# A change to a kernel

A Trainium2 kernel in raw Bass. Each change is traced through the code before it is run; then its result is given, and at the end why.

## The inputs

From the reference program:

~~~python
D_MODEL = 1024
BATCH = 1
SEQ = 1024
DEPTH = 2
HEAD_DIM = 64
A_HEADS = D_MODEL // 4 // HEAD_DIM
A_WIDTH = A_HEADS * HEAD_DIM
B_HEADS = D_MODEL // 2 // (2 * HEAD_DIM)
B_QK = B_HEADS * 2 * HEAD_DIM
B_V = B_HEADS * 2 * HEAD_DIM
C_WIDTH = D_MODEL // 4
MIX_WIDTH = A_WIDTH + B_V + C_WIDTH
IN_COLS = 3 * A_WIDTH + 2 * B_QK + B_V + 3 * C_WIDTH
SPLITS = (A_WIDTH, 2 * A_WIDTH, 3 * A_WIDTH,
          3 * A_WIDTH + B_QK, 3 * A_WIDTH + 2 * B_QK, 3 * A_WIDTH + 2 * B_QK + B_V,
          3 * A_WIDTH + 2 * B_QK + B_V + C_WIDTH, 3 * A_WIDTH + 2 * B_QK + B_V + 2 * C_WIDTH)
DILATED_PATTERNS = ((128, 1), (512, 4), (2048, 16))
Q_BLOCK = 128
CONV_WIDTH = 3
D_FF = ((8 * D_MODEL // 3 + 127) // 128) * 128
ROPE_THETA = 500000.0
ROPE_FRACTION = 4
NORM_EPS = 1e-6
SUBLN_EPS = 1e-5
kernel_name = "hybrid_dilated_diffattn_shortconv_block"
_drawn_inputs = setup_inputs
def setup_inputs(seed: int = 0) -> dict:
    key = jax.random.key(seed)
    ks = jax.random.split(key, 16)
    def nrm(k, shape, scale):
        return jax.random.normal(k, shape, jnp.float32) * scale
    return {
        "x": nrm(ks[0], (BATCH, SEQ, D_MODEL), 1.0),
        "positions": jnp.tile(jnp.arange(SEQ, dtype=jnp.int32)[None, :], (BATCH, 1)),
        "norm_mix_g": 1.0 + nrm(ks[1], (DEPTH, D_MODEL), 0.05),
        "w_in": nrm(ks[2], (DEPTH, D_MODEL, IN_COLS), D_MODEL ** -0.5),
        "lambda_q1": nrm(ks[3], (DEPTH, HEAD_DIM), 0.1),
        "lambda_k1": nrm(ks[4], (DEPTH, HEAD_DIM), 0.1),
        "lambda_q2": nrm(ks[5], (DEPTH, HEAD_DIM), 0.1),
        "lambda_k2": nrm(ks[6], (DEPTH, HEAD_DIM), 0.1),
        "subln_g": 1.0 + nrm(ks[7], (DEPTH, 2 * HEAD_DIM), 0.05),
        "conv_mix_w": nrm(ks[8], (DEPTH, CONV_WIDTH, C_WIDTH), CONV_WIDTH ** -0.5),
        "w_out": nrm(ks[9], (DEPTH, MIX_WIDTH, D_MODEL), MIX_WIDTH ** -0.5),
        "norm_ffn_g": 1.0 + nrm(ks[10], (DEPTH, D_MODEL), 0.05),
        "w_up": nrm(ks[11], (DEPTH, D_MODEL, 2 * D_FF), D_MODEL ** -0.5),
        "conv_ffn_w": nrm(ks[12], (DEPTH, CONV_WIDTH, D_FF), CONV_WIDTH ** -0.5),
        "w_down": nrm(ks[13], (DEPTH, D_FF, D_MODEL), D_FF ** -0.5),
        "final_g": 1.0 + nrm(ks[14], (D_MODEL,), 0.05),
    }
def setup_inputs(seed=0):
    import zlib
    import numpy as np
    out = dict(_drawn_inputs(seed))
    spreads = {}
    factors = {}
    for name, (base, spread) in spreads.items():
        noise = np.random.default_rng([zlib.crc32(name.encode()), seed]).standard_normal(out[name].shape)
        drawn = base * np.exp(spread * noise) if base else spread * noise
        out[name] = __import__('jax').numpy.asarray(drawn.astype(out[name].dtype))
    for name, factor in factors.items():
        out[name] = (out[name] * factor).astype(out[name].dtype)
    return out
~~~

## The kernel

This version passes the check below. Parts that the changes do not touch are left out, as marked.

~~~python
import math
from contextlib import ExitStack
import numpy as np
import concourse.bass as bass
import concourse.mybir as mybir
P = 128
D_MODEL = 1024
SEQ = 1024
DEPTH = 2
HEAD_DIM = 64
A_UNITS = D_MODEL // 4 // P
B_UNITS = D_MODEL // 2 // P
# ... lines 13 to 15 left out
KT = D_MODEL // P
QB = SEQ // P
HALF = 512
# ... lines 19 to 32 left out
W_SLOTS = 2
PAIRS = F_TILES // 2
ADDS = (PAIRS - 1) * KT + 2 * KT
# ... lines 36 to 46 stand in the diff
W_BLOCKS = 2 * W_SLOTS
ROUNDED_BY_POOL = PRODUCTS + W_BLOCKS
F_SLOTS = 4
# ... lines 50 to 53 left out
V_SUBLN_SCALED = V_NEG_LAM + 1
LAY = V_SUBLN_SCALED + 1
V_FFN_G, V_NEXT_G = LAY, LAY + KT
# ... lines 57 to 79 left out
FINAL = ATTENDING - 1
EARLY, OPENED = (0, 1, 2), (3, 4)
LATE = (5, 6, 7)
LATE_ORDER = ((5, 0), (6, 0), (7, 0), (7, 1), (6, 1), (5, 1))
NARROW = "narrow"
OUT_TILES = EARLY + OPENED + (NARROW,) + LATE + (LATE[0],)
OUT_ORDER = OPENED + EARLY + LATE
# ... lines 87 to 89 left out
ATTENTION_TILES = len(PROJECTIONS) + len(OUT_TILES)
# ... lines 91 to 108 left out
def weight_plan():
    plan = []
    for layer in range(DEPTH):
# ... lines 112 to 128 left out
def weight_blocks():
    blocks, products, downs = [], 0, 0
# ... lines 131 to 140 left out
class Seen:
    def __init__(self):
        self.count = {}
    def __call__(self, semaphore, n=1):
        self.count[semaphore] = self.count.get(semaphore, 0) + n
        return self.count[semaphore]
def build(nc, x_t, positions, stream, vectors, first_g, rope, identity, causal, dilation, out_t):
# ... lines 148 to 151 left out
    plan, used_by_halves, blocks_used = weight_plan(), halves_used(), weight_blocks()
    blocks_of_layer = len(blocks_used)
    ctx = ExitStack()
    with ctx:
        def sbuf(name, shape, dtype=f32):
            return ctx.enter_context(nc.sbuf_tensor(name, shape, dtype))
        def sem(name):
            return ctx.enter_context(nc.semaphore(name))
# ... lines 160 to 166 left out
        q_next, k_next = sbuf("q_next", [P, SEQ]), sbuf("k_next", [P, SEQ])
        q_split, k_twice = shared(("q_split", [P, 2, SEQ], f32r), ("k_twice", [P, 2, SEQ], f32r))
        x_first, = shared(("x_first", [P, 2, KT // 2, HALF], f32))
# ... lines 170 to 175 left out
        _, x_second = shared(("below_second", [P, 6, KT // 2, 2, HALF], f32), ("x_second", [P, 2, KT // 2, HALF], f32))
# ... lines 177 to 179 left out
        x_blocks = {}
        for name in ("B22", "T3", "T2", "T4", "B11", "B21", "T1"):
            x_blocks[name] = (sbuf(name + "_hi", [P, KT // 2, HALF], f32r), sbuf(name + "_lo", [P, KT // 2, HALF], f32r))
        more_stage = sbuf("more_stage", [P, F_SLOTS - W_SLOTS, D_MODEL])
        eye, ones = sbuf("eye", [P, P]), sbuf("ones", [P, P])
# ... lines 185 to 189 left out
        total, share = total_share[:, 0, :, :], total_share[:, 1, :, :]
        head_sums = sbuf("head_sums", [P, 2, QB])
        factor = sbuf("factor", [P, 2])
# ... lines 193 to 200 stand in the diff
        shuffled, gated_x, gated_b = h[:, 5, :], h[:, 4, :], h[:, 5, :]
        turn_by = heads[:, 5, 0:2]
        lam, lam_exp = heads[:, 6, 0:2 * DEPTH], heads[:, 7, 0:2 * DEPTH]
        place, angle, turns = (heads[:, n, :] for n in range(2, 5))
        sine, cosine = heads[:, 0, :], heads[:, 1, :]
        squares = ((q_next[:, :], k_next[:, :], v_next[:, :], v_cur[:, :, :].rearrange("p b d -> p (b d)"),
                    padded[:, PAD:], prob[:, 0, 1, :], prob[:, 1, 0, :], prob[:, 1, 1, :]),
                   (q_next[:, :], k_next[:, :], heads[:, :, :].rearrange("p b d -> p (b d)"), rstd_all[:, :],
                    x_squares[:, :], more_x_squares[:, :], padded[:, PAD:]))
        final_heads = v_next[:, :].rearrange("p (b d) -> p b d", d=P)
        diagonal = squares[0][0]
        turned_groups = (padded[:, PAD:PAD + HALF], padded[:, PAD + HALF:])
        low, high = slice(0, HEAD_DIM), slice(HEAD_DIM, P)
        halves_of_t = (slice(0, HALF), slice(HALF, SEQ))
        def bank(b, n=1):
            return ps[:, b:b + n, :].rearrange("p b t -> p (b t)")
        PROJ, SCORE, TURNED, HEAD = 0, 2, 6, 7
        DOWN = SCORE + 2
        SPARE = SCORE + 2
# ... lines 220 to 225 stand in the diff
        def groups(i, dilated):
            return [(j, b, min(4, i + 1 - b)) for j in ((1, 0) if dilated else (0,)) for b in range(0, i + 1, 4)]
        def half_added(layer, m, t):
# ... lines 229 to 233 left out
        def gain_of(layer, column, m):
            return vec[:, layer, column + m:column + m + 1]
        stage_full = [sem(f"stage_full{s}") for s in range(F_SLOTS)]
        stage_free = sem("stage_free")
# ... lines 238 to 249 left out
        half_done, evac_done = sem("half_done"), sem("evac_done")
        down_done, add_done = sem("down_done"), sem("add_done")
        block_raw, block_hi, block_ready = sem("block_raw"), sem("block_hi"), sem("block_ready")
# ... lines 253 to 258 stand in the diff
        zeros_ready = sem("zeros_ready")
        diag_ready, spread_done, rstd_ready = sem("diag_ready"), sem("spread_done"), sem("rstd_ready")
        next_ready, hi_kept, cur_ready = sem("next_ready"), sem("hi_kept"), sem("cur_ready")
# ... lines 262 to 280 left out
        def made(layer, x, k):
            return layer * len(MADE) + MADE.index((x, k)) + 1
        def rounded(layer, x, k):
            return layer * len(ROUNDED) + ROUNDED.index((x, k)) + 1
        def rested(layer, x, k):
            return layer * len(RESTED) + RESTED.index((x, k)) + 1
        def raw(x, k):
            return x_raw[x][:, k, :] if x in x_raw else bank(CHAIN[k])
# ... lines 289 to 318 left out
        def _(sp):
            last_in = {}
            def load(n):
                layer, kind, which, s = plan[n]
                base, place = layer * LAYER_TILES, stages[s]
                if s in last_in:
                    sp.wait_ge(stage_free, last_in[s] + 1)
# ... lines 326 to 334 left out
                else:
                    columns = slice(which * P, (which + 1) * P)
                    rows = place.rearrange("p (u n) -> p u n", n=P)
# ... lines 338 to 347 left out
            def load_h(layer):
                for n, m in enumerate(MIX_ORDER + (FINAL,)):
# ... lines 350 to 356 left out
                    rows = slice(m * P, (m + 1) * P)
                    sp.dma_start(h[:, m, :], (saved_h if layer else x_t)[rows, :]).then_inc(h_back[m], 16)
            def load_x(t, m):
                rows = x_t[m * P:(m + 2) * P, halves_of_t[t]].rearrange("(k p) t -> p k t", p=P)
                sp.dma_start(h[:, m:m + 2, halves_of_t[t]], rows).then_inc(x_in[t][m // 2], 16)
            def load_tables(layer):
# ... lines 363 to 365 left out
                sp.wait_ge(stage_free, layer * len(plan) // DEPTH)
# ... lines 367 to 403 left out
        def _(pool):
            seen = Seen()
            tile, block_at = [0], [0]
            def split():
                layer, kind, _, s = plan[tile[0]]
                n = tile[0] - layer * (len(plan) // DEPTH)
                tile[0] += 1
                wide = slice(0, P * len(EARLY) if kind == NARROW else D_MODEL)
                pool.wait_ge(stage_full[s], seen(stage_full[s], 32 if kind == "out" else 16))
                if n >= W_SLOTS:
                    ahead = n - W_SLOTS if n < ATTENTION_TILES - 1 else n - 1
                    pool.wait_ge(half_done, layer * LAYER_HALVES + used_by_halves[ahead])
                elif layer:
# ... lines 417 to 419 left out
                pool.tensor_tensor(w_lo[:, s, wide], stage[:, s, wide], w_hi[:, s, wide].bitcast(f32), ALU.subtract)\
                    .then_inc(pool_seq, 1)
# ... lines 422 to 430 stand in the diff
                pool.tensor_tensor(out, a, b, op).then_inc(pool_seq, 1)
                pool.wait_ge(pool_seq, seen(pool_seq))
            def round_block(raw):
# ... lines 434 to 438 left out
                pool.tensor_copy(block_of(w_hi, block_at[0]), raw).then_inc(pool_seq, 1)
                pool.wait_ge(pool_seq, seen(pool_seq))
            def rest_of_block(raw):
# ... lines 442 to 445 left out
                pool.tensor_tensor(block_of(w_lo, n), raw, block_of(w_hi, n).bitcast(f32), ALU.subtract)\
                    .then_inc(pool_seq, 1)
                pool.wait_ge(pool_seq, seen(pool_seq))
                pool.sem_inc(block_ready, 1)
# ... lines 450 to 485 stand in the diff
                if rounded:
                    whole_block(a11)
                    whole_block(a22)
                else:
                    pool.sem_inc(block_raw, 2)
                    rest_of_block(a11)
                    rest_of_block(a22)
                combine(s1, a21, a22, ALU.add)
                if not rounded:
                    pool.sem_inc(block_raw, 1)
                combine(s3, a11, a21, ALU.subtract)
                combine(s2, s1, a11, ALU.subtract)
                if rounded:
                    whole_block(s1)
                    whole_block(s2)
                    pool.sem_inc(block_raw, 2)
                else:
                    pool.sem_inc(block_raw, 3)
# ... lines 504 to 508 left out
                pool.sem_inc(block_raw, 1)
                rest_of_block(s4)
                pool.sem_inc(stage_free, 2)
            def down_weights():
                tiles = staged(), staged()
                pool.sem_inc(block_raw, 4)
# ... lines 515 to 517 left out
                pool.sem_inc(stage_free, 2)
            def add_squares(rows, parts, m, other):
                combine(rows[m][:, parts], rows[m][:, parts], rows[other][:, parts], ALU.add)
            def sum_ffn(layer):
                rows = squares[1]
# ... lines 523 to 529 left out
                pool.sem_inc(pairs_ready, 1)
            def sum_last(t):
# ... lines 532 to 536 left out
                pool.sem_inc(pairs_ready, 1)
            def split_mix(layer, m):
# ... lines 539 to 545 left out
                pool.tensor_tensor(lo, h[:, m, :], hi.bitcast(f32), ALU.subtract).then_inc(mix_by_pool, 1)
# ... lines 547 to 552 left out
            for layer in range(DEPTH):
# ... lines 554 to 560 left out
                pool.wait_ge(half_done, layer * LAYER_HALVES + PROJECTED)
                for m in SPLIT_BY_POOL[1:]:
                    split_mix(layer, m)
# ... lines 564 to 569 stand in the diff
                        down_weights()
# ... lines 571 to 577 stand in the diff
        def _(pe):
            seen = Seen()
            tile, half, turned, block_at = [0], [0], [0], [0]
# ... lines 581 to 614 left out
            def out_rows(n, t, b, units, start, stop, between={}):
                s = slot_of(n)
                for u in units:
                    if u in between:
                        between[u]()
                    hi, lo = mixed[u]
                    ended = three_pass(bank(b), s, slice(u * P, (u + 1) * P), hi[:, halves_of_t[t]],
                                       lo[:, halves_of_t[t]], start and u == units[0], stop and u == units[-1])
                return ended
            def block_pass(out, n, w, hi, lo, start, stop):
                columns = slice(w * P, (w + 1) * P)
# ... lines 626 to 636 stand in the diff
                            pe.wait_ge(t1_lo_ready, fresh * KT // 2 + k + 1)
                        else:
                            pe.wait_ge(b_lo_ready, rested(fresh, x, k))
                    ended = block_pass(bank(b), n, k, hi[:, k, :], lo[:, k, :], k == 0, k == KT // 2 - 1)
# ... lines 641 to 664 stand in the diff
                    if x == "T3":
                        pe.wait_ge(first_kept, layer * F_TILES + f + 1)
                    elif x in earlier:
                        pe.wait_ge(combined, before + earlier[x])
                    product(x, b)
            def down(layer, pair):
                blocks = [next_block() for _ in range(4)]
                for m in range(KT):
                    if m % (KT // 2) == 0:
                        here = blocks[m // (KT // 2) * 2:][:2]
# ... lines 675 to 677 left out
                    if pair == 0 and m < 2:
                        pe.wait_ge(combined, PRODUCTS * (layer * F_TILES + 1))
# ... lines 680 to 687 left out
            def last_down(layer):
                blocks = [next_block() for _ in range(4)]
# ... lines 690 to 692 left out
                pe.wait_ge(block_ready, blocks[3] + 1)
                pe.wait_ge(mix_ready, (layer + 1) * F_TILES - 1)
                pe.wait_ge(add_done, half_added(layer, 0, 0) - 1)
                for f in range(2):
                    if f:
                        pe.wait_ge(mix_ready, (layer + 1) * F_TILES)
                    for m, b in enumerate(ROW_BANKS):
                        if f == 0 and b in ADDED_UP:
                            pe.wait_ge(combined, PRODUCTS * ((layer + 1) * F_TILES - 1) + ADDED_UP[b])
# ... lines 702 to 704 left out
                last = layer == DEPTH - 1
# ... lines 706 to 728 left out
            def sum_last_rows(layer):
                pe.wait_ge(partial_ready, seen(partial_ready))
                pe.wait_ge(squares_ready[1], KT * (2 * layer + 2))
                rows = [squares[1][p] for p in (0, OUT_ORDER.index(LATE_ORDER[4][0]), OUT_ORDER.index(LATE_ORDER[5][0]))]
                for b in range(QB // 2):
                    for row in rows:
                        ended = pe.matmul(ps[:, NORM[1], b:b + 1], row[:, HALF + b * P:HALF + (b + 1) * P], ones[:, 0:1],
                                          start=row is rows[0], stop=row is rows[-1])
                ended.then_inc(sum_done, 1)
            def spread(t):
                pe.wait_ge(diag_ready, seen(diag_ready))
                pe.matmul(bank(NORM[t]), ones[:, :], diagonal[:, halves_of_t[t]], start=True, stop=True)\
                  .then_inc(spread_done, 1)
# ... lines 742 to 797 left out
            def turn_group(g, i, dilated, layer, u, n):
                j, b0, blocks = groups(i, dilated)[n]
# ... lines 800 to 810 left out
            def attend_group(g, i, dilated, layer, u, n):
                j, b0, blocks = groups(i, dilated)[n]
# ... lines 813 to 909 left out
            def out_projection(layer):
# ... lines 911 to 935 left out
                between = {(7, 1): {4: lambda: sum_squares(0)}, (6, 1): {2: lambda: spread(0)}}
# ... lines 937 to 946 left out
            pe.matmul(ps[:, HEAD, 0:2 * DEPTH], ones[:, :], lam[:, :], start=True, stop=True).then_inc(lam_summed, 1)
# ... lines 948 to 964 left out
        def _(act):
# ... lines 966 to 972 left out
            def keep_rstd(norm, t):
                act.wait_ge(spread_done, 2 * norm + t + 1)
                act.activation(rstd_all[:, halves_of_t[t]], bank(NORM[t]), ACT.Copy).then_inc(rstd_ready, 1)
# ... lines 976 to 982 left out
            def keep_first_product(layer, f):
                if f:
                    act.wait_ge(value_ready, layer * F_TILES + f)
                act.wait_ge(product_done, PRODUCTS * (layer * F_TILES + f) + 1)
                out = q_next[:, 0:HALF] if f else padded[:, PAD:PAD + HALF]
                act.activation(out, bank(STEADY[0][2]), ACT.Copy).then_inc(first_kept, 1)
            def prepare_ffn(layer):
# ... lines 990 to 994 left out
                def square_late(n):
                    m, t = LATE_ORDER[n]
# ... lines 997 to 1018 stand in the diff
                        act.wait_ge(add_done, half_added(layer, m, t))
                        if layer < DEPTH - 1:
                            head_tile(m, t, gain_of(layer, V_NEXT_G, m))
# ... lines 1022 to 1026 left out
            def keep_turned(g, i, dilated, n):
                size = groups(i, dilated)[n][2] * P
                act.wait_ge(turned_done, turned[0] + 1)
                act.activation(turned_groups[turned[0] % 2][:, 0:size], ps[:, TURNED, 0:size], ACT.Copy)\
                   .then_inc(turned_out, 1)
                turned[0] += 1
            def keep_v():
                act.wait_ge(v_turned, seen(v_turned))
                flat = v_cur[:, :, :].rearrange("p b d -> p (b d)")
                for t in range(2):
                    act.activation(flat[:, halves_of_t[t]], bank(IDLE[t]), ACT.Copy).then_inc(v_kept, 1)
            def keep_mix(layer, u):
                act.wait_ge(heads_turned, seen(heads_turned))
                by = 1.0 if u < A_UNITS else gain_of(layer, V_SUBLN_SCALED, 0)
# ... lines 1041 to 1050 left out
            def keep_first(layer):
                part = halves_of_t[0]
                act.wait_ge(first_rotated, 2 * layer + 1)
                act.activation(q_split[low, 0, part], q_next[low, part], ACT.Copy).then_inc(first_hi_kept, 1)
                act.activation(q_split[high, 1, part], q_next[high, part], ACT.Copy).then_inc(first_hi_kept, 1)
                act.wait_ge(first_rotated, 2 * layer + 2)
                act.activation(k_twice[high, 0, part], k_next[low, part], ACT.Copy).then_inc(first_hi_kept, 1)
                act.activation(k_twice[low, 1, part], k_next[high, part], ACT.Copy).then_inc(first_hi_kept, 1)
            def keep_q(attended, part=slice(0, SEQ)):
# ... lines 1060 to 1062 left out
                act.activation(q_split[low, 0, part], q_next[low, part], ACT.Copy).then_inc(hi_kept, 1)
                act.activation(q_split[high, 1, part], q_next[high, part], ACT.Copy).then_inc(hi_kept, 1)
            def cross_k(attended, part=slice(0, SEQ)):
                act.wait_ge(next_ready, 2 * attended + 2)
                act.activation(k_twice[high, 0, part], k_next[low, part], ACT.Copy).then_inc(hi_kept, 1)
                act.activation(k_twice[low, 1, part], k_next[high, part], ACT.Copy).then_inc(hi_kept, 1)
# ... lines 1069 to 1074 left out
            def keep_head(g, i, u):
# ... lines 1076 to 1078 left out
                if dilated:
                    for j in range(2):
                        act.activation(heads[:, i, HEAD_DIM * j:HEAD_DIM * (j + 1)],
                                       ps[:, HEAD, HEAD_DIM * j:HEAD_DIM * (j + 1)], ACT.Copy,
                                       scale=share[:, g % 2, j:j + 1]).then_inc(head_out, 1)
                else:
                    act.activation(heads[:, i, :], ps[:, HEAD, 0:P], ACT.Copy, scale=share[:, g % 2, 0:1])\
                       .then_inc(head_out, 1)
                    act.activation(ps[:, HEAD, P:2 * P], ps[:, HEAD, 0:P], ACT.Square,
                                   scale=share[:, g % 2, 0:1], accum_out=head_sums[:, u // FINAL, i:i + 1]).then_inc(head_out, 1)
            def split_second_channel(layer):
                act.wait_ge(half_done, layer * LAYER_HALVES + PROJECTED)
                act.wait_ge(conv_done, (layer + 1) * C_UNITS)
                act.activation(x_hi[:, C1, :], h[:, C1, :], ACT.Copy).then_inc(mix_hi_done, 1)
# ... lines 1093 to 1122 left out
            def conv_center(out, tap):
                act.wait_ge(gate_ready, seen(gate_ready))
                act.activation(out, padded[:, PAD:], ACT.Copy, scale=tap).then_inc(gate_used, 1)
            def round_blocks(count):
                for _ in range(count):
# ... lines 1128 to 1132 left out
                    act.activation(block_of(w_hi, at), raw_block(layer, n), ACT.Copy).then_inc(block_hi, 1)
# ... lines 1134 to 1184 left out
            for layer in range(DEPTH):
# ... lines 1186 to 1189 left out
                ahead = None
                for what, n in feed_forward():
# ... lines 1192 to 1198 left out
                    ahead = what
                prepare_next(layer)
        @block.vector
        def _(dve):
            seen = Seen()
            half, adds, sums = [0], [0], [0]
# ... lines 1205 to 1249 left out
            def partial(norm, t, first):
                part, rows = halves_of_t[t], squares[norm % 2]
                if first > 1:
                    dve.wait_ge(pairs_ready, {1: 1, 3: 2, 4: 3 + t}[norm])
                for m in range(first, KT):
                    dve.wait_ge(squares_ready[t], KT * norm + m + 1)
                    other = rows[m][:, part] if m < len(rows) else bank(LAST_SQUARES[t])
# ... lines 1257 to 1261 left out
            def roots(t):
# ... lines 1263 to 1266 left out
                blocks = [P, QB // 2, P]
# ... lines 1268 to 1304 left out
            def tops(layer, u, i):
                g, keys, dilated = step_of(layer, u, i), (i + 1) * P, u < A_UNITS
                mask = dilated_mask if dilated else causal_mask
                if g >= 2:
                    before = (layer, u, i - 1) if i else (layer, u - 1, QB - 1) if u else (layer - 1, FINAL, QB - 1)
# ... lines 1310 to 1348 left out
            def convolve(layer, channel):
# ... lines 1350 to 1352 left out
                for back in (1, 2):
                    dve.scalar_tensor_tensor(out[:, back:], gated_x[:, 0:SEQ - back], gain_of(layer, taps, 2 - back),
                                             out[:, back:], ALU.mult, ALU.add).then_inc(dve_seq, 1)
                    dve.wait_ge(dve_seq, seen(dve_seq))
            def gate_out(channel):
                dve.wait_ge(evac_done, half[0])
                dve.tensor_tensor(h[:, channel, :], gated_b, h[:, channel, :], ALU.mult).then_inc(conv_done, 1)
# ... lines 1360 to 1363 left out
            def rest_of_turned(layer, u, rounded, rested):
                dve.wait_ge(rounded, 2 * (layer + 1))
                for t in range(2):
                    dve.scalar_tensor_tensor(x_lo[:, u, halves_of_t[t]], bank(IDLE[t]),
                                             gain_of(layer, V_SUBLN_SCALED, 0),
                                             x_hi[:, u, halves_of_t[t]].bitcast(f32), ALU.mult, ALU.subtract)\
                       .then_inc(rested, 1)
# ... lines 1371 to 1470 left out
                        add_out(layer, m, t, banks[(2 * n + t) % 4])
                for n, (m, t) in enumerate(LATE_ORDER[:3]):
                    add_out(layer, m, t, PROJ + n % 2)
# ... lines 1474 to 1486 stand in the diff
                    dve.tensor_tensor(lo[:, k, :], raw(x, k), hi[:, k, :].bitcast(f32), ALU.subtract)\
                       .then_inc(b_lo_ready, 1)
                def add_late(n):
                    add_out(layer, *LATE_ORDER[n], PROJ + n % 2)
                partial(norm, 0, SUMMED_FFN)
                roots(0)
                add_late(3)
                dve.wait_ge(squares_ready[1], KT * norm + SUMMED_FFN + 1)
                dve.tensor_tensor(squares[1][0][:, HALF:], bank(LAST_SQUARES[1]), squares[1][0][:, HALF:], ALU.add)\
                   .then_inc(partial_ready, 1)
                dve.wait_ge(spread_done, 2 * norm + 1)
                for k in rows:
                    take("B11", k)
# ... lines 1500 to 1524 stand in the diff
                    for k in rows[1:]:
                        form(x, k, ahead, {"T3": "B12", "T2": "B11"}[x], {"T3": ALU.subtract, "T2": ALU.add}[x])
                        rest(x, k - 1)
                    form(after, 0, x, other, op)
# ... lines 1529 to 1545 stand in the diff
            def add_product(layer, f, n, other, b, out, kept=None, taken=False):
                if kept is not None:
                    dve.wait_ge(kept, layer * F_TILES + f + 1)
                else:
                    dve.wait_ge(combined, sums[0])
                dve.wait_ge(product_done, PRODUCTS * (layer * F_TILES + f) + n)
                if taken:
                    dve.scalar_tensor_tensor(out, bank(b), -1.0, other, ALU.mult, ALU.add).then_inc(combined, 1)
                else:
                    dve.tensor_tensor(out, bank(b), other, ALU.add).then_inc(combined, 1)
                sums[0] += 1
            def combine(layer, f):
                gates, ups = padded[:, PAD:], q_next[:, :]
                low_gates, high_gates, low_ups, high_ups = gates[:, 0:HALF], gates[:, HALF:], ups[:, 0:HALF], ups[:, HALF:]
                u2, u3 = low_gates, high_gates
                add_product(layer, f, 4, low_ups, 3, u2, first_kept)
                add_product(layer, f, 4, u2, 2, high_ups)
                add_product(layer, f, 5, u2, 0, u3)
                add_product(layer, f, 5, u3, 1, low_gates, taken=True)
                add_product(layer, f, 5, u3, 2, high_gates)
                dve.wait_ge(combined, sums[0])
                dve.sem_inc(gate_ready, 1)
                add_product(layer, f, 6, low_ups, 3, low_ups, first_kept)
                convolve_gates(layer, f)
                add_product(layer, f, 7, high_ups, 2, high_ups)
                dve.sem_inc(conv_ready, 1)
                value()
            def convolve_gates(layer, f):
                if f == 0:
                    dve.wait_ge(combined, sums[0])
                    dve.sem_inc(gate_ready, 1)
                dve.wait_ge(gate_used, seen(gate_used))
                for back in (1, 2):
                    tap = gain_of(layer, V_CONV_FFN + TAPS * f, TAPS - 1 - back)
                    dve.scalar_tensor_tensor(k_next[:, :], padded[:, PAD - back:PAD - back + SEQ], tap,
                                             k_next[:, :], ALU.mult, ALU.add).then_inc(dve_seq, 1)
                    dve.wait_ge(dve_seq, seen(dve_seq))
            def value():
                dve.wait_ge(silu_done, seen(silu_done))
                dve.wait_ge(combined, sums[0])
                dve.tensor_tensor(k_next[:, :], k_next[:, :], q_next[:, :], ALU.mult).then_inc(dve_seq, 1)
                dve.wait_ge(dve_seq, seen(dve_seq))
                dve.sem_inc(value_ready, 1)
            def value_rest(f):
                dve.wait_ge(hi_ready, seen(hi_ready))
                dve.tensor_tensor(mix_lo[f % 2], k_next[:, :], mix_hi[f % 2].bitcast(f32), ALU.subtract).then_inc(mix_ready, 1)
            def feed(layer):
                ahead = None
                for what, n in feed_forward():
# ... lines 1595 to 1607 left out
                    ahead = what
# ... lines 1609 to 1618 left out
            def last_norm():
                def out(t, rows):
                    for m in rows:
                        dve.scalar_tensor_tensor(h[:, m, halves_of_t[t]], h[:, m, halves_of_t[t]],
                                                 gain_of(DEPTH - 1, V_NEXT_G, m), bank(NORM[t]),
                                                 ALU.mult, ALU.mult).then_inc(out_ready, 1)
# ... lines 1625 to 1644 left out
            def angles():
# ... lines 1646 to 1648 left out
                dve.tensor_scalar(angle, angle, turn_by[:, 0:1], None, ALU.mult).then_inc(dve_seq, 1)
                dve.wait_ge(dve_seq, seen(dve_seq))
                dve.tensor_scalar(turns, angle, 1 / TWO_PI, None, ALU.mult).then_inc(dve_seq, 1)
                dve.wait_ge(dve_seq, seen(dve_seq))
                dve.tensor_scalar(turns, turns, ROUNDER, None, ALU.add).then_inc(dve_seq, 1)
                dve.wait_ge(dve_seq, seen(dve_seq))
                dve.tensor_scalar(turns, turns, -ROUNDER, None, ALU.add).then_inc(dve_seq, 1)
                dve.wait_ge(dve_seq, seen(dve_seq))
                for part in (TURN_A, TURN_B, TURN_C):
                    dve.scalar_tensor_tensor(angle, turns, -part, angle, ALU.mult, ALU.add).then_inc(dve_seq, 1)
# ... lines 1659 to 1661 left out
                dve.tensor_scalar(turns, angle, -1.0, None, ALU.mult).then_inc(dve_seq, 1)
# ... lines 1663 to 1729 left out
    for layer in range(DEPTH):
# ... lines 1731 to 1757 left out
    for layer in range(DEPTH):
# ... lines 1759 to 1791 left out
~~~

## The check

Each version is built for the chip and then run in the instruction-level simulator with its race detector on. The run must end, and the outputs must be finite and agree with the reference within bounds. A version can fail by a data race, a semaphore race, a deadlock, NaN or inf, wrong values, a read of memory that it has not written, or a refusal by the build. The simulator fills memory that was never written with NaN and refuses most reads of bytes that still belong to an earlier tile.

## Change 1, to the kernel above

~~~diff
--- before.py
+++ after.py
@@ -36,11 +36,13 @@
 SUMMED_FFN, SUMMED = 5, 6
 STEADY = (("A11", "B11", 0), ("A22", "T4", 1), ("S1", "T1", 2), ("S2", "T2", 3), ("S3", "T3", 0), ("A12", "B21", 3),
           ("S4", "B22", 2))
-FIRST = (("A11", "B11", 0), ("A12", "B21", 1), ("S4", "B22", 2), ("S3", "T3", 3), ("S2", "T2", 0), ("A22", "T4", 1),
-         ("S1", "T1", 2))
+FIRST = (("A11", "B11", 0), ("A12", "B21", 1), ("S4", "B22", 2), ("S3", "T3", 3), ("S2", "T2", 0), ("S1", "T1", 1),
+         ("A22", "T4", 2))
 PRODUCTS = len(STEADY)
-MADE = [(x, k) for x in ("B11", "B21", "B22", "B12", "T3", "T2", "T4") for k in range(D_MODEL // 2 // P)]
-ROUNDED = [(x, k) for x in ("B11", "B21", "B22", "T3", "T2", "T1", "T4") for k in range(D_MODEL // 2 // P)]
+MADE = [(x, k) for x in ("B11", "B21", "B22", "T3", "T2", "T4") for k in range(D_MODEL // 2 // P)]
+ROUNDED = [(x, k) for x in ("B11", "B21", "B22", "T3") for k in range(D_MODEL // 2 // P)]
+ROUNDED += [(x, k) for k in range(D_MODEL // 2 // P) for x in ("T2", "T1")]
+ROUNDED += [("T4", k) for k in range(D_MODEL // 2 // P)]
 RESTED = [(x, k) for x in ("B11", "B21", "B22", "T3", "T2", "T4") for k in range(D_MODEL // 2 // P)]
 LAYER_PRODUCTS = PRODUCTS * F_TILES
 HALF_TILE = D_MODEL // 2
@@ -193,8 +195,9 @@
         rs = sbuf("rs", [P, 3, QB])
         ps = ctx.enter_context(nc.psum_tensor("ps", [P, 8, HALF], f32))
         mix_hi, mix_lo = ([mix[:, f, n, :] for f in range(2)] for n in range(2))
-        x_raw = {"B11": x_first[:, 0, :, :], "B21": x_first[:, 1, :, :],
-                 "B12": x_second[:, 0, :, :], "T1": x_second[:, 1, :, :]}
+        x_raw = {"B11": x_first[:, 0, :, :], "B12": x_second[:, 0, :, :], "T1": x_second[:, 1, :, :]}
+        kept_b21, second_rstd = x_first[:, 1, :, :], k_next[:, 0:HALF]
+        early_sums = [x_second[:, 0, n, :] for n in range(3)]
         mixed = [(x_hi[:, u, :], x_lo[:, u, :]) for u in range(MIX_UNITS)]
         mixed[0] = (mix_for_tables[:, 0, :], mix_for_tables[:, 1, :])
         stages = [stage[:, n, :] for n in range(W_SLOTS)] + [more_stage[:, n, :] for n in range(F_SLOTS - W_SLOTS)]
@@ -220,6 +223,7 @@
         IDLE = (SCORE + 1, SCORE + 3)
         ROW_BANKS, RING = (4, 5, 6, 7, 0, 1, 3, 2), (4, 5, 0, 1)
         NORM, THIRD, LAST_SQUARES = (SCORE, SCORE + 1), (TURNED, HEAD), (TURNED, HEAD)
+        SPREAD_AGAIN = SCORE
         CHAIN = (4, 5, 6, 7)
         ADDED_UP = {0: 3, 1: 4, 3: 6, 2: 7}
         OPEN_BANKS = {OPENED[0]: (PROJ, PROJ + 1), OPENED[1]: (SCORE, SCORE + 2)}
@@ -253,6 +257,8 @@
         product_done, first_kept, combined = sem("product_done"), sem("first_kept"), sem("combined")
         xn_ready, b_hi_ready, b_lo_ready = sem("xn_ready"), sem("b_hi_ready"), sem("b_lo_ready")
         t1_made, t1_lo_ready = sem("t1_made"), sem("t1_lo_ready")
+        b21_kept, b12_scaled, b12_made = sem("b21_kept"), sem("b12_scaled"), sem("b12_made")
+        spread_again, second_kept = sem("spread_again"), sem("second_kept")
         tables_saved, tables_back = sem("tables_saved"), sem("tables_back")
         squares_ready, pairs_ready = [sem(f"squares_ready{t}") for t in range(2)], sem("pairs_ready")
         partial_ready, sum_done = sem("partial_ready"), sem("sum_done")
@@ -422,9 +428,10 @@
                 pool.wait_ge(pool_seq, seen(pool_seq))
                 pool.sem_inc(w_ready, 1)
                 pool.sem_inc(stage_free, 1)
-            def staged():
-                s = plan[tile[0]][3]
-                tile[0] += 1
+            def staged(ahead=None):
+                s = plan[tile[0] + (ahead or 0)][3]
+                if ahead is None:
+                    tile[0] += 1
                 pool.wait_ge(stage_full[s], seen(stage_full[s], 16))
                 return stages[s][:, 0:HALF_TILE], stages[s][:, HALF_TILE:]
             def combine(out, a, b, op):
@@ -450,36 +457,44 @@
             def whole_block(raw):
                 round_block(raw)
                 rest_of_block(raw)
-            def first_weights(layer):
-                (a11, a12), (a21, a22) = staged(), staged()
-                whole_block(a11)
-                whole_block(a12)
-                s3 = a11
+            def first_sums():
+                (a11, a12), (a21, a22) = staged(1), staged(2)
+                s3, s4, s2 = early_sums
                 combine(s3, a11, a21, ALU.subtract)
-                s4 = a12
                 combine(s4, a12, a22, ALU.subtract)
                 combine(s4, s4, s3, ALU.add)
-                whole_block(s4)
-                whole_block(s3)
-                s2 = a11
-                combine(s2, a22, s3, ALU.subtract)
-                whole_block(s2)
-                whole_block(a22)
+                s1 = a21
+                combine(s1, a21, a22, ALU.add)
+                combine(s2, s1, a11, ALU.subtract)
+                return (a11, a12, s4, s3, s2), (s1, a22)
+            def first_weights(layer, ahead, last):
+                tile[0] += 2
+                for raw in ahead[:2]:
+                    whole_block(raw)
+                pool.sem_inc(stage_free, 1)
+                for raw in ahead[2:]:
+                    whole_block(raw)
+                s1, a22 = last
+                whole_block(s1)
+                pool.wait_ge(second_kept, layer + 1)
                 for k in range(KT // 2):
-                    pool.wait_ge(xn_ready, made(layer, "B12", k))
+                    pool.wait_ge(b12_scaled, layer * KT // 2 + k + 1)
+                    pool.tensor_tensor(x_raw["B12"][:, k, :], x_raw["T1"][:, k, :], second_rstd, ALU.mult)\
+                        .then_inc(b12_made, 1)
+                pool.wait_ge(b12_made, (layer + 1) * KT // 2)
+                for k in range(KT // 2):
+                    pool.wait_ge(xn_ready, made(layer, "B11", k))
                     pool.tensor_tensor(x_raw["T1"][:, k, :], x_raw["B12"][:, k, :], x_raw["B11"][:, k, :], ALU.subtract)\
                         .then_inc(t1_made, 1)
                     pool.wait_ge(t1_made, layer * KT // 2 + k + 1)
-                s1 = a21
-                combine(s1, a21, a22, ALU.add)
-                whole_block(s1)
                 hi, lo = x_blocks["T1"]
                 for k in range(KT // 2):
                     pool.wait_ge(b_hi_ready, rounded(layer, "T1", k))
                     pool.tensor_tensor(lo[:, k, :], x_raw["T1"][:, k, :], hi[:, k, :].bitcast(f32), ALU.subtract)\
                         .then_inc(t1_lo_ready, 1)
                     pool.wait_ge(t1_lo_ready, layer * KT // 2 + k + 1)
-                pool.sem_inc(stage_free, 2)
+                whole_block(a22)
+                pool.sem_inc(stage_free, 1)
             def weights(rounded):
                 (a11, a12), (a21, a22) = staged(), staged()
                 s1, s2, s3, s4 = a22, a11, a21, a12
@@ -564,6 +579,7 @@
                 for _ in range(len(OUT_TILES) - 3):
                     split()
                 sum_ffn(layer)
+                sums = first_sums()
                 split()
                 for what, n in feed_forward():
                     if what == "down":
@@ -571,7 +587,7 @@
                     elif n:
                         weights(n == 1)
                     else:
-                        first_weights(layer)
+                        first_weights(layer, *sums)
             for t in range(2):
                 sum_last(t)
         @block.tensor
@@ -626,11 +642,13 @@
                 pe.matmul(out, block_of(w_hi, n)[:, columns], hi, start=start, stop=False)
                 pe.matmul(out, block_of(w_hi, n)[:, columns], lo, start=False, stop=False)
                 return pe.matmul(out, block_of(w_lo, n)[:, columns], hi, start=False, stop=stop)
-            def product(x, b, fresh=None):
+            def product(x, b, fresh=None, between={}):
                 n = next_block()
                 pe.wait_ge(block_ready, n + 1)
                 hi, lo = x_blocks[x]
                 for k in range(KT // 2):
+                    if k in between:
+                        between[k]()
                     if fresh is not None:
                         pe.wait_ge(b_hi_ready, rounded(fresh, x, k))
                         if x == "T1":
@@ -641,24 +659,27 @@
                 ended.then_inc(product_done, 1)
             def first_products(layer):
                 before = layer * PRODUCTS * F_TILES
+                between = {"B11": {2: lambda: sum_last_rows(layer)}, "B21": {3: lambda: spread_second(layer)}}
                 for _, x, b in FIRST:
-                    if x == "B21":
-                        spread(1)
                     if x in ("B11", "B21"):
                         take_bank(b)
+                    elif x == "B22":
+                        pe.wait_ge(second_kept, layer + 1)
                     elif x == "T2":
                         pe.wait_ge(first_kept, layer * F_TILES + 1)
+                    elif x == "T1":
+                        pe.wait_ge(combined, before + 1)
                     elif x == "T4":
-                        pe.wait_ge(combined, before + 1)
-                    elif x == "T1":
                         pe.wait_ge(combined, before + 3)
-                    product(x, b, layer)
-                    if x == "B11":
-                        sum_last_rows(layer)
+                    product(x, b, layer, between.get(x, {}))
+            def spread_second(layer):
+                spread(1)
+                pe.matmul(bank(SPREAD_AGAIN), ones[:, :], diagonal[:, HALF:], start=True, stop=True)\
+                  .then_inc(spread_again, 1)
             def products(layer, f):
                 before = PRODUCTS * (layer * F_TILES + f)
                 if f == 1:
-                    earlier = {"B11": 2 - PRODUCTS, "T4": 5 - PRODUCTS, "T1": 0, "T2": 4 - PRODUCTS, "B21": 1, "B22": 5}
+                    earlier = {"B11": 2 - PRODUCTS, "T4": 6 - PRODUCTS, "T1": 0, "T2": 4 - PRODUCTS, "B21": 1, "B22": 5}
                 else:
                     earlier = {"B11": 3 - PRODUCTS, "T4": 4 - PRODUCTS, "T1": 0, "T2": 6 - PRODUCTS, "B21": 1, "B22": 5}
                 for _, x, b in STEADY:
@@ -997,22 +1018,34 @@
                     act.wait_ge(evac_done, done + 2 * (KT - len(LATE)) + n + 1)
                     p = OUT_ORDER.index(m)
                     square_tile(squares[1][p][:, halves_of_t[t]] if p < KT - 1 else bank(LAST_SQUARES[t]), m, t)
-                def round_rows(x):
-                    for k in range(KT // 2):
-                        if x == "T1":
-                            act.wait_ge(t1_made, layer * KT // 2 + k + 1)
-                        else:
-                            act.wait_ge(xn_ready, made(layer, x, k))
-                        act.activation(x_blocks[x][0][:, k, :], raw(x, k), ACT.Copy).then_inc(b_hi_ready, 1)
+                def round_row(x, k):
+                    if x == "T1":
+                        act.wait_ge(t1_made, layer * KT // 2 + k + 1)
+                    else:
+                        act.wait_ge(xn_ready, made(layer, x, k))
+                    act.activation(x_blocks[x][0][:, k, :], raw(x, k), ACT.Copy).then_inc(b_hi_ready, 1)
+                def round_rows(*blocks):
+                    for x, k in ROUNDED:
+                        if x in blocks:
+                            round_row(x, k)
                 for n in range(4):
                     square_late(n)
                 round_rows("B11")
                 square_late(4)
+                round_rows("B21")
                 square_late(5)
-                round_rows("B21")
+                for k in range(KT // 2):
+                    act.activation(kept_b21[:, k, :], raw("B21", k), ACT.Copy).then_inc(b21_kept, 1)
+                for k in range(KT // 2):
+                    act.activation(x_raw["T1"][:, k, :], h[:, k, HALF:], ACT.Copy, scale=gain_of(layer, V_FFN_G, k))\
+                       .then_inc(b12_scaled, 1)
+                act.wait_ge(spread_again, layer + 1)
+                act.activation(second_rstd, bank(SPREAD_AGAIN), ACT.Copy).then_inc(second_kept, 1)
                 keep_first_product(layer, 0)
-                for x in ("B22", "T3", "T2", "T1", "T4"):
-                    round_rows(x)
+                round_rows("B22")
+                round_rows("T3")
+                round_rows("T2", "T1")
+                round_rows("T4")
             def prepare_next(layer):
                 for t in range(2):
                     for m in range(KT):
@@ -1474,13 +1507,17 @@
             def first_blocks(layer):
                 norm, rows = 2 * layer + 1, range(KT // 2)
                 def take(x, k):
-                    m, t = {"B11": (k, 0), "B21": (KT // 2 + k, 0), "B12": (k, 1), "B22": (KT // 2 + k, 1)}[x]
+                    m, t = {"B11": (k, 0), "B21": (KT // 2 + k, 0), "B22": (KT // 2 + k, 1)}[x]
                     dve.scalar_tensor_tensor(raw(x, k), h[:, m, halves_of_t[t]], gain_of(layer, V_FFN_G, m),
                                              bank(NORM[t]), ALU.mult, ALU.mult).then_inc(xn_ready, 1)
                 def form(x, k, ahead, other, op):
                     dve.wait_ge(b_lo_ready, rested(layer, ahead, k))
-                    dve.wait_ge(xn_ready, made(layer, other, k))
-                    dve.tensor_tensor(raw(x, k), raw(ahead, k), raw(other, k), op).then_inc(xn_ready, 1)
+                    if other == "B12":
+                        dve.wait_ge(b12_made, layer * KT // 2 + k + 1)
+                    else:
+                        dve.wait_ge(xn_ready, made(layer, other, k))
+                    by = kept_b21[:, k, :] if other == "B21" else raw(other, k)
+                    dve.tensor_tensor(raw(x, k), raw(ahead, k), by, op).then_inc(xn_ready, 1)
                 def rest(x, k):
                     dve.wait_ge(b_hi_ready, rounded(layer, x, k))
                     hi, lo = x_blocks[x]
@@ -1500,25 +1537,23 @@
                 for k in rows:
                     rest("B11", k)
                 add_late(4)
-                add_late(5)
                 for k in rows:
                     take("B21", k)
+                rest("B21", 0)
+                rest("B21", 1)
+                add_late(5)
+                rest("B21", 2)
+                rest("B21", 3)
                 roots(1)
-                for k in rows:
-                    rest("B21", k)
+                dve.wait_ge(b21_kept, (layer + 1) * KT // 2)
+                dve.wait_ge(b_lo_ready, rested(layer, "B21", rows[-1]))
                 dve.wait_ge(spread_done, 2 * norm + 2)
                 take("B22", 0)
-                take("B22", 1)
-                rest("B22", 0)
-                take("B22", 2)
-                rest("B22", 1)
-                take("B22", 3)
-                rest("B22", 2)
-                take("B12", 0)
-                rest("B22", 3)
+                for k in rows[1:]:
+                    take("B22", k)
+                    rest("B22", k - 1)
                 add_product(layer, 0, 2, padded[:, PAD:PAD + HALF], 1, q_next[:, 0:HALF], first_kept)
-                for k in rows[1:]:
-                    take("B12", k)
+                rest("B22", rows[-1])
                 form("T3", 0, "B22", "B12", ALU.subtract)
                 for x, ahead, after, other, op in (("T3", "B22", "T2", "B11", ALU.add),
                                                    ("T2", "T3", "T4", "B21", ALU.subtract)):
@@ -1529,17 +1564,19 @@
                     rest(x, rows[-1])
                 gates = padded[:, PAD:]
                 low_gates, high_gates, high_ups = gates[:, 0:HALF], gates[:, HALF:], q_next[:, HALF:]
-                u2, u3 = low_gates, high_gates
-                add_product(layer, 0, 5, u2, 0, u2)
-                for k in rows[1:]:
+                u2, u3 = low_gates, low_gates
+                for k in (1, 2):
                     form("T4", k, "T2", "B21", ALU.subtract)
                     rest("T4", k - 1)
-                rest("T4", rows[-1])
+                add_product(layer, 0, 5, u2, 0, u2)
                 add_product(layer, 0, 5, u2, 2, high_ups)
+                form("T4", 3, "T2", "B21", ALU.subtract)
+                rest("T4", 2)
+                rest("T4", 3)
                 add_product(layer, 0, 5, u2, 3, u3)
-                add_product(layer, 0, 6, u3, 1, low_gates, taken=True)
-                add_product(layer, 0, 7, high_ups, 2, high_ups)
-                add_product(layer, 0, 7, u3, 2, high_gates)
+                add_product(layer, 0, 6, high_ups, 1, high_ups)
+                add_product(layer, 0, 6, u3, 1, high_gates)
+                add_product(layer, 0, 7, u3, 2, low_gates, taken=True)
                 convolve_gates(layer, 0)
                 dve.sem_inc(conv_ready, 1)
                 value()
~~~

### Trace

1. The diff, hunk by hunk.
 - Constants: `FIRST` swaps the last two products (S1·T1 in bank 1, A22·T4 in bank 2). `MADE` loses B12. `ROUNDED` interleaves T2 and T1 per k.
 - Buffers: `kept_b21` takes the bytes of old raw B21, `second_rstd = k_next[:, 0:HALF]`, and `early_sums` are three views of x_second[:, 0].
 - Bank `SPREAD_AGAIN` = SCORE = 2, plus five semaphores.
 - Pool: `staged(ahead)`, `first_sums`, new `first_weights`, and `first_sums()` called before the last `split()`.
 - PE: `between` hooks, `spread_second`, new waits, `earlier["T4"]` = 6 − PRODUCTS.
 - ACT: `round_row`, B21 copies, B12 scaling, second rstd copy.
 - DVE: `take`, `form`, B21/B22 order, tail of the combination.

2. Does raw B21 still have a place? `raw(x, k)` returns `bank(CHAIN[k])` for names outside `x_raw`, so B21 now lives in banks 4..7, as B22, T3, T2 and T4 do. LAST_SQUARES are banks 6 and 7. DVE reads bank 6 in `partial(norm, 0, SUMMED_FFN)` and bank 7 in the partial_ready add, both earlier on DVE than `take("B21", k)`. ACT's write of bank 7 in `square_late` precedes that add through squares_ready[1].
 ROW_BANKS is used by the down pass, not yet begun in layer 0. THIRD is (6, 7) and belongs to the projection. `add_late` uses PROJ + n % 2, banks 0 and 1. No bank overlap appears.

3. Is `LATE_ORDER[5]` squared late enough? `square_late(4)` and `square_late(5)` wait on evac_done. ACT order: B11 rounding, square_late(4), B21 rounding, square_late(5). Square 4 waits for add_late(4), which precedes take B21; B21 rounding needs only the takes; square 5 waits for add_late(5), which follows `rest("B21", 1)`, needing roundings 0 and 1. ACT has issued those. `roots(1)` needs sum_done, which needs squares_ready[1] complete. No cycle.
 Which of these squares uses bank 7? p = OUT_ORDER.index(m), OUT_ORDER = (3,4,0,1,2,5,6,7). p = 7 means m = 7; LATE_ORDER has (7,0) at 2 and (7,1) at 3. Squares 4 and 5 are m = 6 and m = 5, p = 6 and 5, in SBUF rows. Bank 7 is therefore finished before B21.

4. PE order. B11 hook at k = 2 runs `sum_last_rows`, which waits partial_ready and squares_ready[1] at KT·(2·layer+2), so square 5. Square 5 needs B21 rounded by ACT, rest B21 0 and 1, and add_late(5). Does add_late(5) need PE? The output rows were issued before first_products, so no.
 The rounding of B11 k = 2, 3 precedes square_late(4). B11 has started in bank 0, while add_late(5) reads bank 1 and add_late(4) bank 0. `take_bank(0)` guards the first. For bank 1 `take_bank` stands before B21. NORM[1] is bank 3, columns 0..3, while DVE reads NORM[0] = bank 2. Inserting another matmul group in bank 3 halfway through bank 0's group leaves bank 0's written bits alone, since by the Trainium skill on PSUM the zero region is only the output's bank.

5. `spread_second` at B21, k = 3: spread(1) waits diag_ready, from roots(1), after rest("B21", 3). The hook stands before the k = 3 matmul, and nothing DVE awaits before roots(1) depends on it.
 SPREAD_AGAIN writes bank 2: who last used it? DVE takes B11 and B21 from NORM[0] = bank 2. The diag_ready increment follows those takes in DVE program order. Are the takes complete? Each raw B21 was rounded by ACT after xn_ready, and rest waited b_hi_ready of k = 3, so every bank 2 read has ended before roots(1). ACT's keep_rstd is for another norm. Bank 2 is free.

6. Bank 2's next writer is B22's product. PE waits `second_kept >= layer+1`, raised by ACT's copy out of bank 2. That closes the write. B22's bank is 2, S3·T3 is bank 3: NORM[1] is read by take B22 0..3. T3's product waits rounding of T3, formed after these. Closed.

7. `second_rstd` occupies k_next[:, 0:HALF]. squares[0] and squares[1] both contain k_next; squares[1][1] is summed by Pool in sum_ffn or by partial. rows 0, 6 and 5 feed sum_last_rows, so for t = 1, row 1 was merged by Pool before pairs_ready. Its t = 0 columns 0:HALF, the overlapped ones, were merged by Pool too, before the pairs_ready that partial(norm, 0) waits for. spread_again follows diag_ready, which follows both. Diagonal is squares[0][0] = q_next[:, :], disjoint from k_next.
 The next writer is `conv_center`, into k_next, on ACT after gate_ready; DVE raises that after combined, after T1. Pool's reads of second_rstd ended with b12_made before T1. Closed.
 q_next: the diagonal half 1 is read by two spreads, and q_next[:, 0:HALF] is written by add_product after first_kept. high_ups = q_next[:, HALF:] is written by add_product 5, after product 5 on PE, which completes after the spreads.

8. x_second. early_sums overwrite x_second[:, 0, 0..2], declared in one `shared` call with `below_second`; x_raw["T1"] is x_second[:, 1]. These are [P, HALF] each, matching a11. The shared arena also holds "below_second" of shape [P, 6, KT/2, 2, HALF]; other groups by `shared` are on left-out lines. Both early_sums and x_second[:, 1] are now written earlier than before.
 Previously DVE's take B12 and Pool's T1 wrote them after spread(1). Now Pool writes early_sums after sum_ffn and before the last split. What else is in the arena? Lines 170 to 175 and 177 to 179 are omitted. sum_ffn runs over squares of row tiles, and waits for squares that follow h adds, so attention has ended by then: its first OUT products were waited by splits. If x_hi or x_lo (mixed) shares this arena, out_projection's late tiles still read them. The name "below_second" suggests padding above x_lo: x_second sits past 6·4·2·HALF elements = 24576 elements = 96 KiB. Its first component 6·(KT/2·2·HALF) equals 6·SEQ·4, like six [P, 8? ] blocks. x_hi and x_lo of [P, 8, SEQ] are 32 KiB each; the arena at 96 KiB offset would lie beyond them. What occupies the following 16 KiB cannot be read in print.

9. Correction to the 96 KiB figure: 6·4·2·512 = 24576 fp32 is indeed 96 KiB; if it is one member of a single tuple, the arena reaches 112 KiB. The leading `_` may instead denote an offset pad. Either way the other occupant is unprinted, so the shared bytes remain open.

10. B12 path. ACT writes x_raw["T1"] = h[:, k, HALF:]·gain after square_late(5). h[:, k] for k = 0..3, t = 1 was evacuated long before (EARLY and OPENED), and ACT had squared it. Pool multiplies by second_rstd after `second_kept` and `b12_scaled`. b12_made is awaited whole at (layer+1)·4 before T1 overwrites x_raw["T1"]. x_raw["B12"] slice 0..2 are early_sums: S3, S4, S2. whole_block of each has ended, since rest_of_block waits pool_seq. Does w_hi rounding by ACT matter? `whole_block` rounds on Pool. Closed. The order gain·h then rstd is as before.

11. Pool deadlock check. whole_block(s1) is the sixth block, W_BLOCKS = 4, so it waits on product 2's release. S2 fifth block waits product 1 done, S1 waits product 2 (B21). Product 2 needs roots and spread, no Pool. Then Pool makes B12, while DVE's T3 waits b12_made. Then T1 waits ACT's rounding, which interleaves T2 k, T1 k: T2 formed by DVE from T3. DVE meanwhile waits for `first_kept` and product 2 in `add_product`. T2 forms need T3 rested, all without Pool. `ROUNDED` T1 k = 3 comes before T4, and DVE forms T4 0 before rest T2 3. Finally A22 is the seventh block, waits product 3. PE reaches T4 last. Product T2 (fifth) waits first_kept. Fine.

12. Staging. Before the final split, `staged(1)` and `staged(2)` wait full slots and advance `seen`; the split then takes plan[tile[0]] itself, another slot. With F_SLOTS = 4 for the first ffn pair, plan slots after W_SLOTS alternate; `seen` is per semaphore. If a staged slot equalled the final split's slot, seen would be out of order; three successive tiles in distinct slots are needed. The loader waits stage_free as last_in[s] + 1, a count in tile order: split raises one; first_weights raises 1 after A11, A12, then 1 at the end. After the first single increment the loader may refill the slot of tile 1, A11|A12: a11 and a12 have been fully read (s3, s4, s2 used them already; both blocks whole). The second frees a21|a22. Correct. Old `last_in` meaning still holds, and load_tables' count is unchanged.

13. DVE tail. Products by FIRST: 1 A11B11 b0, 2 A12B21 b1, 3 S4B22 b2, 4 S3T3 b3, 5 S2T2 b0, 6 S1T1 b1, 7 A22T4 b2. u2 = P1 + P5; high_ups = u2 + P3, u3 = u2 + P4 in place; then high_ups += P6; high_gates = u3 + P6; low_gates = u3 − P7. Steady: U2 = P1+S2T2; high_ups = U2 + S3?? steady index 4 is S2T2 with bank 3, 5 is S3T3 bank 0, U3 = U2+S3T3, low_gates = U3 − A22T4 (bank 1), high_gates = U3 + S1T1 (bank 2), high_ups = U2 + S1T1 + S4B22. Matches.

14. PE thresholds. Sums: 1 add 2, 2 u2 (bank 0), 3 high_ups (bank 2), 4 u3 (bank 3), 5 and 6 bank 1, 7 bank 2. T1 in bank 1 waits 1; T4 in bank 2 waits 3. At f = 1: B11 b0 waits 2; T4 b1 waits 6; T1 b2 waits 7 (0 offset); T2 b3 waits 4. All match. B11 at f = 1 reads x_blocks only. Last f = 0 combined at `down` is unchanged.

15. kept_b21 is copied by ACT from banks 4..7; DVE waits b21_kept at 4 and its own b_lo_ready before take B22 reuses them. T1 reads raw B11 while DVE T2 reads it; both reads. x_raw B11 is not overwritten by T2, which is in CHAIN. Form in place on CHAIN for T3 over B22 waits rest; ACT's rounding is implied by rest's wait. B11's own xn wait in Pool and DVE is covered.

16. Weighing: banks, counts, algebra and waits agree. The riskiest new access is early_sums, closed in part by sum_ffn's wait on late-stage squares, with sharing unprinted. The forecast is that the change passes.

Verdict before the run: it passes the check (chance of passing: 69 in 100).

### Result

The version failed with a data race.

~~~text
PsumBankConflict: PSUM bank conflict (core 0): Activation READ(ps) and the earlier DVE READ(ps) both use PSUM bank 6, partitions 0-31, and nothing orders them: the earlier instruction is DVE instruction #683 and engine Activation is only synchronized with DVE instructions through #682.
Prior Instruction I-21371 : DVE TensorTensor wait:S[b_hi_ready]>=7 out=[dt.float32r@B21_lo_set+1024:[[2048, 128], [1, 512]]] in=[dt.float32@ps_set+3072:[[4096, 128], [1, 512]], dt.float32@B21_hi_set+1024:[[2048, 128], [1, 512]]] op=AluOpType.subtract  update:S[b_lo_ready]++1
Current Instruction I-17658 : ACT Activation out=[dt.float32@x_first_set+3072:[[4096, 128], [1, 512]]] in=[dt.float32@ps_set+3072:[[4096, 128], [1, 512]], 0, 1, 0] func=ActivationFunctionType.Copy  update:S[b21_kept]++1
~~~

## Trying a fix

DVE instruction #683, `rest("B21", 2)` in layer 0, reads bank 6 (`CHAIN[2]`) after `b_hi_ready` reaches 7. ACT's copy into `kept_b21[:, 2, :]`, at element 1024 + 2048 = 3072 of `x_first`, reads the same bank. The change moved raw B21 into PSUM and added that copy with no wait. `square_late(5)` gives ACT only `add_late(5)`, which DVE issues before `rest("B21", 2)` and `rest("B21", 3)`, so rows 0 and 1 are ordered and rows 2 and 3 are not. A repair has to order ACT's read of each bank against DVE's. Waiting on `b_lo_ready` for B21's row k does so. Delaying the rests until `b21_kept` would cure it too, but would move `roots(1)` behind the copies. The same wait mends row 3.

~~~diff
--- before.py
+++ after.py
@@ -1036,4 +1036,5 @@
                 square_late(5)
                 for k in range(KT // 2):
+                    act.wait_ge(b_lo_ready, rested(layer, "B21", k))
                     act.activation(kept_b21[:, k, :], raw("B21", k), ACT.Copy).then_inc(b21_kept, 1)
                 for k in range(KT // 2):
~~~

The waits are for 5, 6, 7 and 8 in layer 0, each raised by the DVE subtraction that reads the same bank. Those subtractions need only B21's roundings and `add_late(5)`, all ahead of the copies, so no cycle arises. `take("B22", 0)` still waits for `b21_kept`. No buffer or count changes. What remains is a fault the first one hid, likeliest in the unprinted sharing of `x_second` or in the staging slots that `first_sums` reads early. Chance of passing: 73 in 100.

The patched version passed the check.

The run ended without a failure, so the cause held, and no fault showed in `x_second` or the staging slots, where the forecast rested on left-out lines. The patched version was not run on a chip. The patch cures the conflict. It holds ACT's copies of rows 2 and 3, and the B12 scaling behind them, until the rest of the same row has ended; the waits for rows 0 and 1 name an order that already held. The other cure named above, delaying the rests until `b21_kept`, holds for rows 2 and 3 only: the rests of rows 0 and 1 stand before `add_late(5)`, which `square_late(5)` awaits before the copies, so delaying those would close a cycle.

## Why change 1 failed

The rule is in the message, and in the Trainium skill's page on PSUM: ScalarE and VectorE on one bank and quadrant collide even when both only read, and readers mostly get wrong data. Before the change raw B21 lay in SBUF and ACT only rounded it, with no `kept_b21` copy, so these lines shared no bank. On a chip an overlap of the two reads would raise `PSUM_COLLISION` and could corrupt what they read (not run).

The trace in hindsight. Step 15 went wrong. It checked that `b21_kept` and `b_lo_ready` hold back `take("B22", 0)`, that is, later writers of banks 4 to 7. It never set ACT's `act.activation(kept_b21[:, k, :], raw("B21", k), ACT.Copy)` against DVE's `rest`, which reads the same bank.

Step 2 had already placed B21 in banks 4 to 7, yet it tested only older occupants before finding "No bank overlap appears". Step 3 held half of the missing order: add_late(5) "follows `rest("B21", 1)`". The other half is in the printed code, which puts `rest("B21", 2)` and `rest("B21", 3)` after it. Setting that DVE order beside ACT's copy loop, which had no wait of its own, shows k = 2 and 3 unordered. The patched version adds one wait per row there.

Step 16's statement that banks and waits agree is false for the same reason.

To carry over. When a change moves a buffer from SBUF into PSUM or adds a reader of a bank, pair the accesses that different engines (ScalarE, VectorE, and TensorE as a writer) make to the same bank and quadrant, reads against reads included, and name what orders each pair, row by row.
